# A change to a kernel

A Trainium2 kernel in Tile. Each change is traced through the code before it is run; then its result is given, and at the end why.

## The inputs

From the reference program:

~~~python
D_MODEL = 2048
BATCH = 1
SEQ = 512
DEPTH = 1
BRANCH_WIDTH = 1024
N_BRANCH = 3
A_HEADS = 8
A_KV_HEADS = 2
A_HEAD_DIM = 128
A_WIDTH = A_HEADS * A_HEAD_DIM
IDX_HEADS = 16
IDX_DIM = 64
TOPK_MAX = 256
IDX_SCALE = (IDX_DIM ** -0.5) * (IDX_HEADS ** -0.5)
A_SCALE = A_HEAD_DIM ** -0.5
B_HEADS = 8
B_Q_RANK = 512
B_KV_RANK = 256
B_NOPE = 128
B_ROPE = 64
B_QK_DIM = B_NOPE + B_ROPE
B_V = 128
B_WIDTH = B_HEADS * B_V
B_SCALE = B_QK_DIM ** -0.5
ROPE_THETA = 10000.0
N_MEM = 256
C_HEADS = 4
C_HEAD_DIM = 256
C_WIDTH = C_HEADS * C_HEAD_DIM
C_SCALE = C_HEAD_DIM ** -0.5
REL_BUCKETS = 32
REL_MAX_DIST = 128
Q_BLOCK = 128
EPS = 1e-6
IN_SIZES = (
    A_WIDTH,
    A_KV_HEADS * A_HEAD_DIM,
    A_KV_HEADS * A_HEAD_DIM,
    A_WIDTH,
    IDX_HEADS * IDX_DIM,
    IDX_DIM,
    IDX_HEADS,
    B_Q_RANK,
    B_KV_RANK,
    B_ROPE,
    B_WIDTH,
    C_WIDTH,
    C_WIDTH,
    N_BRANCH * D_MODEL,
)
IN_WIDTH = int(sum(IN_SIZES))
_drawn_inputs = setup_inputs
def setup_inputs(seed: int = 0) -> dict:
    key = jax.random.key(seed)
    ks = jax.random.split(key, 24)
    f32 = jnp.float32
    def nrm(k, shape, fan_in):
        return jax.random.normal(k, shape, f32) * (fan_in ** -0.5)
    def gain(k, shape):
        return 1.0 + 0.02 * jax.random.normal(k, shape, f32)
    x = jax.random.normal(ks[0], (BATCH, SEQ, D_MODEL), f32)
    mem = jax.random.normal(ks[1], (BATCH, N_MEM, D_MODEL), f32)
    positions = jnp.broadcast_to(jnp.arange(SEQ, dtype=jnp.int32)[None, :], (BATCH, SEQ))
    rel_bias = 0.5 * jax.random.normal(ks[2], (REL_BUCKETS, A_HEADS), f32)
    return {
        "x": x,
        "mem": mem,
        "positions": positions,
        "rel_bias": rel_bias,
        "norm_g": gain(ks[3], (DEPTH, D_MODEL)),
        "mem_norm_g": gain(ks[4], (DEPTH, D_MODEL)),
        "w_in": nrm(ks[5], (DEPTH, D_MODEL, IN_WIDTH), D_MODEL),
        "a_q_norm_g": gain(ks[6], (DEPTH, A_HEAD_DIM)),
        "a_k_norm_g": gain(ks[7], (DEPTH, A_HEAD_DIM)),
        "b_q_lat_norm_g": gain(ks[8], (DEPTH, B_Q_RANK)),
        "b_kv_lat_norm_g": gain(ks[9], (DEPTH, B_KV_RANK)),
        "w_b_uq": nrm(ks[10], (DEPTH, B_Q_RANK, B_HEADS * B_QK_DIM), B_Q_RANK),
        "w_b_ukv": nrm(ks[11], (DEPTH, B_KV_RANK, B_HEADS * (B_NOPE + B_V)), B_KV_RANK),
        "b_q_norm_g": gain(ks[12], (DEPTH, B_QK_DIM)),
        "b_k_norm_g": gain(ks[13], (DEPTH, B_QK_DIM)),
        "w_mem_kv": nrm(ks[14], (DEPTH, D_MODEL, 2 * C_WIDTH), D_MODEL),
        "c_q_norm_g": gain(ks[15], (DEPTH, C_HEAD_DIM)),
        "c_k_norm_g": gain(ks[16], (DEPTH, C_HEAD_DIM)),
        "w_branch": nrm(ks[17], (DEPTH, N_BRANCH, BRANCH_WIDTH, D_MODEL), BRANCH_WIDTH),
        "w_out": nrm(ks[18], (DEPTH, D_MODEL, D_MODEL), D_MODEL),
    }
def setup_inputs(seed=0):
    import zlib
    import numpy as np
    out = dict(_drawn_inputs(seed))
    spreads = {}
    factors = {'norm_g': 8.0,
     'mem_norm_g': 8.0,
     'a_q_norm_g': 8.0,
     'a_k_norm_g': 8.0,
     'b_q_lat_norm_g': 8.0,
     'b_kv_lat_norm_g': 8.0,
     'b_q_norm_g': 8.0,
     'b_k_norm_g': 8.0,
     'c_q_norm_g': 8.0,
     'c_k_norm_g': 8.0}
    for name, (base, spread) in spreads.items():
        noise = np.random.default_rng([zlib.crc32(name.encode()), seed]).standard_normal(out[name].shape)
        drawn = base * np.exp(spread * noise) if base else spread * noise
        out[name] = __import__('jax').numpy.asarray(drawn.astype(out[name].dtype))
    for name, factor in factors.items():
        out[name] = (out[name] * factor).astype(out[name].dtype)
    return out
~~~

## The kernel

This version passes the check below. Parts that the changes do not touch are left out, as marked.

~~~python
import math
from contextlib import ExitStack, contextmanager
import numpy as np
import concourse.bass as bass
import concourse.tile as tile
from concourse import mybir
from concourse._compat import with_exitstack
F32 = mybir.dt.float32
F32R = mybir.dt.float32r
BF = mybir.dt.bfloat16
I32 = mybir.dt.int32
AF = mybir.ActivationFunctionType
# ... lines 13 to 60 left out
        self.wrote, self.read = {}, {}
# ... lines 62 to 147 left out
        self.plan.read[t.tensor.name] = {"slot": self.free(tag, bufs)}
# ... lines 149 to 174 left out
class Free(Ring):
# ... lines 176 to 179 left out
    def bank(self, shape):
        r = min(self.rings, key=lambda r: r.next_free())
# ... lines 182 to 203 left out
class Kern:
    LOOK = 3
# ... lines 206 to 282 left out
    def stream(self):
# ... lines 284 to 293 left out
        for ji, jb in enumerate(jobs):
            jb["lids"] = []
            for r in jb["raws"]:
# ... lines 297 to 302 left out
                elif jb["c"].get("early"):
                    tag = "wraw" if ji % 7 < 3 else "mraw"
# ... lines 305 to 331 left out
                    nc.sync.dma_start(r, l["src"]())
                raw[st["nload"]] = r
                st["nload"] += 1
                most -= 1
        def done(*ids):
            for i in ids:
                loads[i]["done"] = True
                raw.pop(i)
            load_some(99)
        def new_pair():
            return [self.wp.tile([P, 2, 512], F32R, name=n, tag=n, bufs=4) for n in ("whi", "wlo")]
        def flush():
            while st["lo"]:
                st["lo"].pop(0)["f"]()
        def tick():
            for x in st["lo"]:
                x["wait"] -= 1
            if st["lo"] and st["lo"][0]["wait"] <= 0:
                flush()
        self.tick = tick
        def halves(jb, src, w, ids=(), now=False):
            h, l = new_pair()
            h, l = h[:, :, :w], l[:, :, :w]
            nc.scalar.activation(h, src, AF.Copy)
            flush()
            jb["hl"] = (h, l)
            def low():
                tt(l, src, h, op=OP.subtract)
                done(*ids)
            st["lo"].append(dict(f=low, wait=1 if "kp" in jb["c"] else 2, job=st["nprep"]))
            if now:
                flush()
        def prep(jb):
            c, w = jb["c"], jb["cols"]
            if "kp" not in c or jb["ready"]:
                i, = jb["lids"]
                halves(jb, raw[i][:, :, :w], w, [i])
                return
            g, sh, p, kb = jb["g"], jb["sh"], jb["p"], jb["kb"]
            if p == "P1":
                g["ids"] = jb["lids"]
                g["11"], g["12"], g["22"] = [raw[i][:, :, :w] for i in jb["lids"]]
                halves(jb, g["11"], w, now=True)
                tt(g["11"], g["12"], g["11"], op=OP.subtract)
            elif p == "P5":
                if kb == 0:
                    sh["T2"] = self.gp.tile([P, c["kp"], 512], F32, name="T2", tag="t2")
                tt(sh["T2"][:, 2 * kb:2 * kb + 2, :w], g["22"], g["11"], op=OP.subtract)
                halves(jb, g["11"], w, g["ids"][:1])
            elif p == "P6":
                tt(g["12"], g["22"], g["12"], op=OP.subtract)
                done(g["ids"][2])
                halves(jb, sh["T2"][:, 2 * kb:2 * kb + 2, :w], w)
                self.flags.add("P6 made")
            elif p == "P7":
                halves(jb, g["12"], w, g["ids"][1:2])
            elif p == "P2":
                g["ids"] = jb["lids"]
                g["21"], g["22"] = [raw[i][:, :, :w] for i in jb["lids"]]
                t2 = sh["T2"][:, 2 * kb:2 * kb + 2, :w]
                tt(t2, g["21"], t2, op=OP.subtract)
                halves(jb, g["21"], w, g["ids"][:1])
            elif p == "P4":
                halves(jb, sh["T2"][:, 2 * kb:2 * kb + 2, :w], w)
            else:
                halves(jb, g["22"], w, g["ids"][1:2])
        def prep_upto(n):
            while st["nprep"] < min(n, len(jobs)):
                jb = jobs[st["nprep"]]
                if "kp" in jb["c"] and not jb["ready"] and not {"hops", "%s made" % jb["p"]} & self.flags:
                    return
                load_some(99)
                prep(jb)
                st["nprep"] += 1
        for f in self.first_loads:
            f()
            load_some(1)
        yield "boot"
        def wait(need):
            return any(n and n not in self.flags for n in (need if isinstance(need, tuple) else (need,)))
# ... lines 412 to 420 stand in the diff
            need = c["need"]
            if callable(need):
                need = need(jb["p"], jb["kb"]) if strassen else need(jb["k"])
            while wait(need) or jb["first"] and wait(c.get("start")):
                yield "stall"
            if st["lo"] and st["lo"][0]["job"] <= ji:
                flush()
            wh, wl = jb["hl"]
            if strassen:
                sets, kb, p = jb["sh"], jb["kb"], jb["p"]
                if jb["first"]:
                    if c.get("pre") and p == "P1":
                        c["pre"]()
                    ring = (self.pg, self.pn)[(self.turn + (p in ("P6", "P7"))) % 2]
                    sets[p] = [ring.bank([P, 512]) for _ in range(2)]
                    if p == "P7":
                        self.turn += 1
                banks = sets[dict(P2="P1", P4="P7", P3="P5").get(p, p)]
                fresh = p in ("P1", "P6", "P7", "P5")
                op = c["ops"][p]
                for t in range(2):
                    for kk in range(2):
                        k = 2 * kb + kk
                        for x, (a, b) in enumerate(((0, wh), (0, wl), (1, wh))):
                            mm(banks[t][:, :jb["cols"]], op(a, k, t), b[:, kk], start=fresh and k == 0 and x == 0,
                               stop=jb["last"] and kk == 1 and x == 2, skip_group_check=True)
                        if jb["ready"] and kk == 0:
                            yield
                    if jb["last"]:
                        c["sinks"](p, t, sets)
                    if t == 0:
                        yield
                jb.pop("hl")
                if ji + 1 < len(jobs) and jobs[ji + 1].get("c") is not c:
                    self.flags.add("strassen %d" % self.chunks.index(c))
                yield
                continue
            if jb["first"]:
                if c.get("pre"):
                    c["pre"]()
                ring = c.get("ring") or self.pg
                ring = ring() if callable(ring) else ring
                c["ps"] = [ring.bank([P, 512]) for _ in range(c["nb"])]
            acts = [c["act"](jb["k"] + kk) for kk in range(2)]
            self.backlog = self.CLEAR if jb["last"] and "gates" in self.flags else self.BACKLOG
            order = [(kk, b) for kk in range(2) for b in range(c["nb"])]
            if jb["first"] or jb["last"]:
                order.sort(key=lambda x: x[1])
            if ji == 0:
                for x, (a, w) in enumerate(((0, wh), (1, wh), (0, wl))):
                    for kk, b in order:
                        mm(c["ps"][b], acts[kk][a][:, b * P:(b + 1) * P], w[:, kk], start=kk == x == 0, stop=False)
                        yield
                jb.pop("hl")
                continue
            for kk, b in order:
                k = jb["k"] + kk
                ah, al = acts[kk]
                s, e = k == 0, k == c["nk"] - 1
                p = c["ps"][b]
                if c["mode"] == "tm":
                    n = c["cols"]
                    sl = slice(b * P, (b + 1) * P)
                    mm(p[:, :n], ah[:, sl], wh[:, kk, :n], start=s, stop=False)
                    mm(p[:, :n], ah[:, sl], wl[:, kk, :n], start=False, stop=False)
                    mm(p[:, :n], al[:, sl], wh[:, kk, :n], start=False, stop=e)
                else:
                    m = min(P, c["cols"] - b * P)
                    sl = slice(b * P, b * P + m)
                    mm(p[:m], wh[:, kk, sl], ah, start=s, stop=False)
                    mm(p[:m], wh[:, kk, sl], al, start=False, stop=False)
                    mm(p[:m], wl[:, kk, sl], ah, start=False, stop=e)
                if e:
                    c["evac"](b, p)
                if (kk, b) == order[-1]:
                    jb.pop("hl")
                    if c.get("post") and e:
                        c["post"]()
                yield
    SLACK = (500.0, 300.0)
# ... lines 501 to 512 left out
    def run(self, main, threads):
# ... lines 514 to 544 left out
        for r in main:
            if r == "boot":
# ... lines 547 to 581 left out
    def small_loads(self):
        nc, A, cp = self.nc, self.A, self.cp
        self.cst = cp.tile([P, 33], F32, name="cst")
        nc.gpsimd.dma_start(self.cst, A["consts"])
        def col(name, src, n):
            t = cp.tile([P, n], F32, name=name)
            nc.gpsimd.dma_start(t, src.rearrange("o (n p) -> p (o n)", p=P),)
            return t
        self.g_x = col("g_x", A["norm_g"], KT)
        self.g_aq = col("g_aq", A["a_q_norm_g"], 1)
        self.g_ak = col("g_ak", A["a_k_norm_g"], 1)
        self.g_bl = col("g_bl", A["b_q_lat_norm_g"], 4)
        self.g_bk = col("g_bk", A["b_kv_lat_norm_g"], 2)
        self.g_bqn = col("g_bqn", A["b_q_norm_g"][:, :P], 1)
        self.g_bkn = col("g_bkn", A["b_k_norm_g"][:, :P], 1)
        self.g_cq = col("g_cq", A["c_q_norm_g"], 2)
        self.g_ck = col("g_ck", A["c_k_norm_g"], 2)
        self.g_bqr = cp.tile([P, 64], F32, name="g_bqr")
        nc.gpsimd.dma_start(self.g_bqr, A["b_q_norm_g"][:, P:].to_broadcast([P, 64]))
        self.g_bkr = cp.tile([P, 64], F32, name="g_bkr")
        nc.gpsimd.dma_start(self.g_bkr, A["b_k_norm_g"][:, P:].to_broadcast([P, 64]))
    def rotary_tables(self, pool):
        nc, A, cp = self.nc, self.A, self.cp
        pos = A["positions"]
        pi = pool.tile([P, NT], I32, name="pos_i")
        nc.gpsimd.dma_start(pi, pos.rearrange("o (n p) -> p (o n)", p=P))
        pf = pool.tile([P, NT], F32, name="pos_f")
        nc.vector.tensor_copy(pf, pi)
        n = NT * 32
        ang = pool.tile([P, NT, 32], F32, name="ang")
        nc.vector.tensor_tensor(ang, bc(pf, [P, NT, 32], 2), bc(self.cst[:, 1:33], [P, NT, 32], 1),
                                op=OP.mult)
        k = pool.tile([P, NT, 32], F32, name="rk")
        kh = pool.tile([P, NT, 32], F32, name="rkh")
        kl = pool.tile([P, NT, 32], F32, name="rkl")
        M = 12582912.0
        nc.vector.tensor_scalar(k, ang, 1.0 / (2 * math.pi), M, op0=OP.mult, op1=OP.add)
        nc.vector.tensor_scalar(k, k, M, None, op0=OP.subtract)
        nc.vector.tensor_scalar(kh, k, M * 4096.0, M * 4096.0, op0=OP.add, op1=OP.subtract)
        nc.vector.tensor_tensor(kl, k, kh, op=OP.subtract)
        two_pi = 2 * math.pi
        c1 = float(np.float32(round(two_pi * 2 ** 9) / 2 ** 9))
        c2 = float(np.float32(round((two_pi - c1) * 2 ** 21) / 2 ** 21))
        c3 = float(np.float32(two_pi - c1 - c2))
        r = ang
        for c in (c1, c2, c3):
            for kk in (kh, kl):
                nc.vector.scalar_tensor_tensor(r, kk, -c, r, op0=OP.mult, op1=OP.add)
        pi_f = float(np.nextafter(np.float32(math.pi), np.float32(0)))
        nc.vector.tensor_scalar(r, r, pi_f, -pi_f, op0=OP.min, op1=OP.max)
        self.sin = cp.tile([P, NT, 32], F32, name="sin")
        self.cos = cp.tile([P, NT, 32], F32, name="cos")
        nc.scalar.activation(self.sin, r, AF.Sin)
        nc.vector.tensor_scalar(k, r, -1.0, None, op0=OP.mult)
        nc.vector.tensor_tensor(k, r, k, op=OP.max)
        nc.vector.tensor_scalar(k, k, -1.0, math.pi / 2, op0=OP.mult, op1=OP.add)
        nc.scalar.activation(self.cos, k, AF.Sin)
    def sum_squares(self, pool, xs, dst):
        nc = self.nc
        junk = pool.tile([P, 1024], BF, name="junk", tag="junk")
        parts = pool.tile([P, 4], F32, name="parts", tag="parts", bufs=2)
        for i, x in enumerate(xs):
            nc.scalar.activation(junk[:, :x.shape[1]], x, AF.Square, accum_out=parts[:, i:i + 1])
            yield
            yield
        nc.vector.tensor_reduce(dst, parts[:, :len(xs)], axis=AX.X, op=OP.add)
    def turn_tokens(self, n, src, half, gain, name, boot=False):
        nc = self.nc
        per = 4 // n
        prev = None
        def finish():
            k0, pt = prev
            ks = range(k0, k0 + per)
            ps = [pt[:, k - k0].rearrange("p a b -> p (a b)") for k in ks]
            for k, x in zip(ks, ps):
                nc.scalar.activation(half(k)[0], x, AF.Copy, scale=gain[:, k:k + 1])
            for k, x in zip(ks, ps):
                nc.vector.scalar_tensor_tensor(half(k)[1], x, gain[:, k:k + 1], half(k)[0], op0=OP.mult,
                                               op1=OP.subtract)
                self.flags.add("%s%d" % (name, k))
# ... lines 662 to 669 stand in the diff
                nc.tensor.transpose(pt[:, k - k0, t], x, self.ident)
            if prev:
# ... lines 672 to 685 stand in the diff
        yield from self.turn_tokens(2, lambda t, k: (xs[k // 4][:, t, k % 4 * P:(k % 4 + 1) * P], xs[k // 4]),
                                    lambda k: (hi[:, k], lo[:, k]), self.g_m, "mem", True)
        self.flags.add("mem")
        ss = pool.tile([P, 2], F32, name="m_ss")
        v = pool.tile([P, 2], F32, name="m_v")
        for t in range(2):
            yield from self.sum_squares(pool, [x[:, t] for x in xs], ss[:, t:t + 1])
        yield
        nc.vector.tensor_scalar(v, ss, 1.0 / D, EPS, op0=OP.mult, op1=OP.add)
        self.rsqrt(pool, self.mem_rs, v, 2)
    def x_thread(self, pool):
        nc = self.nc
        src = self.A["x"][0]
        yield "mem"
        xs = []
        ss = pool.tile([P, NT], F32, name="x_ss")
        rs = pool.tile([P, NT], F32, name="x_rs")
        v = pool.tile([P, NT], F32, name="x_v")
        for t in range(NT):
            xs.append([])
            for q in range(2):
                x = pool.tile([P, 1024], F32, name="px", tag="px", bufs=8)
                nc.sync.dma_start(x, src[t * P:(t + 1) * P, q * 1024:(q + 1) * 1024])
                xs[t].append(x)
                for _ in range(self.REST):
                    yield
        self.small_loads()
        for t in range(NT):
            yield xs[t]
            yield from self.sum_squares(pool, xs[t], ss[:, t:t + 1])
        yield [ss]
        nc.vector.tensor_scalar(v, ss, 1.0 / D, EPS, op0=OP.mult, op1=OP.add)
        self.rsqrt(pool, rs, v, NT)
        for t in range(NT):
            for x in xs[t]:
                nc.vector.tensor_scalar(x, x, rs[:, t:t + 1], None, op0=OP.mult)
                yield
        yield from self.turn_tokens(NT, lambda t, k: (xs[t][k // 8][:, k % 8 * P:(k % 8 + 1) * P], xs[t][k // 8]),
                                    self.act_h, self.g_x, "x")
        self.flags.add("x")
        self.rotary_tables(pool)
        yield "iq0 begun"
        self.open_gates()
    def spill_tile(self, key, nb, cols):
        t = self.dp.tile([P, nb, cols], F32, name="sp_" + key)
        self.sp[key] = t
        return t
    def stage(self):
        return self.wp.tile([P, 2, 512], F32, name="stage", tag="ev", bufs=4)
    def to_dram(self, key, nb, cols, scale=None, sums=()):
        nc = self.nc
        dt = self.spill_tile(key, nb, cols)
        box = {}
        def evac(b, p):
            if b % 2 == 0:
                box["st"] = self.stage()
            st = box["st"]
            src, dst = p[:, :cols], st[:, b % 2, :cols]
            sc = 1.0 if scale is None else scale()[:, b:b + 1]
            if b % 2 == 0:
                nc.scalar.activation(dst, src, AF.Copy, scale=sc)
            else:
                if scale is None:
                    nc.vector.tensor_copy(dst, src)
                else:
                    nc.vector.tensor_scalar(dst, src, sc, None, op0=OP.mult)
                nc.gpsimd.dma_start(dt[:, b - 1:b + 1], st[:, :, :cols])
            if b == nb - 1:
                self.flags.add(key)
            def squares():
                for c0, c1, d in sums:
                    junk = self.wp.tile([P, 512], BF, name="junk", tag="junk")
                    nc.scalar.activation(junk[:, :c1 - c0], st[:, b % 2, c0:c1], AF.Square, accum_out=d(b))
                if b == nb - 1:
                    self.flags.add(key + " sums")
            if sums:
                self.defer(squares, b == nb - 1)
        return evac
    def silu_to_dram(self, key):
        nc = self.nc
        dt = self.spill_tile(key, 4, 512)
        box = {}
        def evac(b, p):
            if b % 2 == 0:
                box["st"] = self.stage()
            st = box["st"][:, b % 2]
            nc.scalar.activation(st, p, AF.Tanh, scale=0.5)
            nc.vector.scalar_tensor_tensor(st, st, 1.0, p, op0=OP.add, op1=OP.mult)
            if b % 2:
                nc.gpsimd.dma_start(dt[:, b - 1:b + 1], box["st"])
        return evac
    def latent_thread(self):
        nc = self.nc
        yield "gates"
        for i, (key, n, gain, (hi, lo)) in enumerate((("bcq", 512, self.g_bl, self.cqT),
                                                      ("bckv", 256, self.g_bk, self.ckT))):
            yield key + " sums"
            rs = self.lp.tile([P, NT], F32, name="l_rs", tag="l_rs")
            v = self.lp.tile([P, NT], F32, name="l_v", tag="l_v")
            ss = self.l_ss[:, i]
            for half in range(n // 256):
                raw = self.lp.tile([P, NT, 256], F32, name="lraw", tag="lraw")
                nc.gpsimd.dma_start(raw, self.sp[key][:, :, half * 256:half * 256 + 256])
                if half == 0:
                    yield [ss]
                    nc.vector.tensor_scalar(v, ss, 1.0 / n, EPS, op0=OP.mult, op1=OP.add)
                    self.rsqrt(self.lp, rs, v, NT)
                yield [raw]
                nc.vector.tensor_tensor(raw, raw, bc(rs, [P, NT, 256], 2), op=OP.mult)
# ... lines 795 to 802 left out
            self.flags.add(key + "T")
# ... lines 804 to 847 left out
    def c_thread(self):
        nc = self.nc
        yield "ipool"
        with self.slots("cpool") as pool:
# ... lines 852 to 862 left out
            yield "cq1 sums"
# ... lines 864 to 869 left out
            for h in range(4):
                c, j = divmod(h, 2)
                rs = rs_c[:, h]
                yield [q, k, v]
                nc.vector.tensor_tensor(k, k, bc(rs[:, 4:6], [P, 2, 256], 2), op=OP.mult)
# ... lines 875 to 898 left out
                self.c_now = (pool, rs, c, j, qh, ql, kh, kl)
# ... lines 900 to 912 left out
    def c_part(self, t2):
        nc = self.nc
        for h in range(4):
            yield "c%d" % h
            pool, rs, c, j, qh, ql, kh, kl = self.c_now
# ... lines 918 to 935 left out
            yield from self.softmax(pool, [(pr[:, i], pg[:, i]) for i in range(2)], rs[:, 2 * t2:2 * t2 + 2],
# ... lines 937 to 964 left out
    def b_thread(self):
# ... lines 966 to 970 left out
        with self.slots("bpool", side="right") as pool:
# ... lines 972 to 984 left out
            yield "ukv3 sums"
# ... lines 986 to 991 left out
            for h in range(8):
                rs = rs_b[:, h]
# ... lines 994 to 996 left out
                nc.vector.tensor_tensor(kv[:, :, :P], kv[:, :, :P], bc(rs[:, 4:], [P, NT, P], 2), op=OP.mult)
                nc.vector.tensor_tensor(qk[:, :, 1], self.kpe, bc(rs[:, 4:], [P, NT, 64], 2), op=OP.mult)
# ... lines 999 to 1033 left out
                self.b_now = (pool, rs, qh, ql, kh, kl, qs, rh, rl)
# ... lines 1035 to 1051 left out
    def b_part(self, x):
# ... lines 1053 to 1056 left out
        for h in range(8):
            yield "b%d" % h
            pool, rs, qh, ql, kh, kl, qs, rh, rl = self.b_now
# ... lines 1060 to 1077 left out
            yield from self.softmax(pool, blocks, rs[:, tiles[0]:tiles[-1] + 1], "b%d_" % x, True, pg)
# ... lines 1079 to 1123 left out
    def idx_thread(self, apre, kpool):
        nc = self.nc
        yield "gates"
        with self.slots("ipool") as pool:
# ... lines 1128 to 1154 left out
            def finish(pd, t, hs):
                S = (t + 1) * P
                n = len(hs)
                r = pool.tile([P, 512], F32, name="i_r", tag="i_r")
                nc.scalar.activation(r[:, :n * S], pd[:, :n * S], AF.Relu)
                self.pm.release(pd)
                yield [r]
                for i, h in enumerate(hs):
                    x = r[:, i * S:(i + 1) * S]
                    if h == 0:
                        nc.vector.tensor_scalar(sc[t], x, iw[:, t, 0:1], None, op0=OP.mult)
                    else:
                        nc.vector.scalar_tensor_tensor(sc[t], x, iw[:, t, h:h + 1], sc[t], op0=OP.mult, op1=OP.add)
            for hp in range(8):
# ... lines 1169 to 1188 left out
                for t, hs in ((1, (0, 1)), (2, (0,)), (2, (1,)), (3, (0,)), (3, (1,))):
# ... lines 1190 to 1197 left out
                    yield from finish(pd, t, [2 * hp + a for a in hs])
# ... lines 1199 to 1237 left out
    def a_prepare(self):
# ... lines 1239 to 1278 left out
        rs = pool.tile([P, NT, 10], F32, name="a_rs")
# ... lines 1280 to 1287 left out
        self.rsqrt(pool, rs.rearrange("p a b -> p (a b)"), vv.rearrange("p a b -> p (a b)"), NT * 10)
        nc.vector.tensor_scalar(rs[:, :, :8], rs[:, :, :8], A_SCALE, None, op0=OP.mult)
        self.a_rs = rs
        for g in range(2):
            kk = akv[:, :, g * P:(g + 1) * P]
            nc.vector.tensor_tensor(kk, kk, bc(rs[:, :, 8 + g], [P, NT, P], 2), op=OP.mult)
# ... lines 1294 to 1313 left out
        def add(pb, b, jq):
            js = slice(jq * 8, jq * 8 + 8)
            bs = slice(b * P, (b + 1) * P)
            m = self.mask[t][:, bs].rearrange("p (s g) -> p s g", s=4)[:, :, js]
            m = bc(m, [P, 4, 4, 8], 1)
            dst = [bm[g][:, :, bs].rearrange("p h (s g) -> p h s g", s=4)[:, :, :, js] for g in range(2)]
            part = [[pb[:, :, i, 4 * g:4 * g + 4].rearrange("p g h s -> p h s g") for i in range(2)]
                    for g in range(2)]
            for g in range(2):
                nc.vector.tensor_tensor(dst[g], part[g][0], m, op=OP.add)
            for g in range(2):
                nc.vector.tensor_tensor(dst[g], part[g][1], dst[g], op=OP.add)
            self.pm.release(pb)
# ... lines 1327 to 1489 left out
    def strassen_chunk(self, w, to, final=None, done=None, tail=False, n=512):
# ... lines 1491 to 1548 left out
    def rows_chunk(self, keys, cols, sums):
        nc = self.nc
        for key in keys:
            self.spill_tile(key, NT, 512)
        left = {key: NT for key in keys}
        def done(st, i, j):
            for t in range(2):
                def squares(t=t):
                    for c0, c1, d in sums[j]:
# ... lines 1558 to 1560 left out
                    if not left[keys[j]]:
                        self.flags.add(keys[j])
                        self.flags.add(keys[j] + " sums")
# ... lines 1564 to 1567 left out
    def keys_chunk(self, win):
# ... lines 1569 to 1572 left out
        def done(st, i, j):
# ... lines 1574 to 1576 left out
            for t in range(2 if j else 0):
                def squares(t=t, last=t == 1 and not left[1]):
# ... lines 1579 to 1582 left out
                    if last:
                        self.flags.add("bckv sums")
# ... lines 1585 to 1591 left out
    def t_thread(self):
# ... lines 1593 to 1595 left out
        for c in range(2):
            b = {(i, j): self.w_out_half(i, c, j) for i in range(2) for j in range(2)}
            sums = {n: self.dp.tile([P, 2, 4, 512], F32, name="w" + n) for n in ("T1", "T2", "T3", "T4")}
            self.w_sums[c] = sums
            start = dict(T1=b[0, 0], T2=b[1, 1], T3=b[0, 1], T4=b[1, 0])
            yield "strassen %d" % (first + 4 * c)
            for n in ("T1", "T3", "T2", "T4"):
                for q in range(2):
                    nc.gpsimd.dma_start(sums[n][:, q], start[n][q])
                    yield
                    yield
            for x, adds in enumerate(([("T1", b[0, 1]), ("T3", b[1, 1])],
                                      [("T2", [sums["T1"][:, q] for q in range(2)])],
                                      [("T4", [sums["T2"][:, q] for q in range(2)])])):
                yield "strassen %d" % (first + 4 * c + 1 + x)
                for n, src in adds:
                    for q in range(2):
                        nc.gpsimd.dma_start(sums[n][:, q], src[q], accum_op=OP.add)
                        yield
                        yield
        self.flags.add("w sums")
# ... lines 1617 to 1665 left out
    def branch_chunk(self, i, n, c):
# ... lines 1667 to 1669 left out
        def get(key, tag, h, bufs):
            g = self.bp.tile([P, 2, 512], F32, name=tag, tag=tag, bufs=bufs)
            nc.gpsimd.dma_start(g, self.sp[key][:, 2 * h:2 * h + 2, cs])
# ... lines 1673 to 1691 left out
                def add():
                    nc.vector.tensor_tensor(m, box["m"][b // 2][:, b % 2], g, op=OP.add)
# ... lines 1694 to 1701 left out
        def post():
# ... lines 1703 to 1724 left out
            def sums(d):
# ... lines 1726 to 1740 left out
            for d in range(4):
                steps += [[(turn, d)]]
                if d:
                    steps[-1].append((halves, d - 1))
                    if odd and not late:
                        steps.append([(sums, d - 1)])
            steps += [[(halves, 3)]] + ([[(sums, 3)]] if odd and not late else [])
            for x, s in enumerate(steps):
                self.defer(lambda s=s: [f(d) for f, d in s], x == len(steps) - 1 and not late, 1 if odd and not late else 2)
            for d in range(4 if late else 0):
                self.defer(lambda d=d: sums(d), d == 3, 5)
# ... lines 1752 to 1822 left out
        if c == 0:
            self.first_x = lambda: (load(1), load(0))
        w = dict(P1=raw(0, 0), P2=raw(1, 0), P3=raw(1, 1), P5=ready("T1"), P6=ready("T2"), P7=ready("T3"), P4=ready("T4"))
        self.strassen(w, 8, {p: op(p) for p in PRODUCTS}, sinks, need, pre=pre)
    def build(self):
        ctx, tc, A = self.ctx, self.tc, self.A
        self.flags, self.sp, self.chunks, self.later, self.kept = set(), {}, [], [], []
        self.turn = 0
        pool = lambda n, **k: ctx.enter_context(self.slots(n, **k))
        self.cp = pool("cp", line=0)
        self.wp = pool("wp")
        hpool, hpool2 = ExitStack(), ExitStack()
        edge = ctx.enter_context(self.tc.tile_pool(name="edge", bufs=1, side="right"))
        edge.tile([P, (LINE - 32) // 4], F32, name="edge")
        self.hp = [hpool.enter_context(self.slots("hp", side="right")),
                   hpool2.enter_context(self.slots("hp2", side="right"))]
        self.dp = pool("dp", space=DRAM)
        self.pg = Ring(self.plan, ctx.enter_context(tc.tile_pool(name="pg", bufs=4, space=PSUM)), "pg", 4)
        banks = ctx.enter_context(ExitStack())
        ring = lambda n, k, hold=False: Ring(self.plan, banks.enter_context(
            tc.tile_pool(name=n, bufs=k, space=PSUM, reuse_waits="tile")), n, k, hold)
        def pair_rings():
            self.pas, self.pbs = [[ring(n + x, 1) for x in "01"] for n in ("pa", "pb")]
            self.pa, self.pb = Pair(*self.pas), Pair(*self.pbs)
        pair_rings()
        def own_rings():
            self.pm = Free([ring("pm%d" % i, 1, True) for i in range(4)])
        bpool, tpool, gpool, ppool, apre, kpool = [ExitStack() for _ in range(6)]
        def open_gates():
            spool.close()
            banks.close()
            self.pn = ring("pn", 4)
            self.gp = gpool.enter_context(self.slots("gp"))
            self.flags.add("strassen pool")
        self.open_gates = open_gates
        def close_gates():
            gpool.close()
            banks.close()
            own_rings()
            self.pers = ppool.enter_context(self.slots("pers"))
            self.mask = [self.pers.tile([P, (t + 1) * P], F32, name="mask%d" % t) for t in range(NT)]
            self.lp = lpool.enter_context(self.slots("lpool", side="right"))
            self.cqT = [self.lp.tile([P, 4, T], F32R, name="cqT%d" % i) for i in range(2)]
            self.ckT = [self.lp.tile([P, 2, T], F32R, name="ckT%d" % i) for i in range(2)]
            self.flags.add("gates")
        def close_h():
            yield "z end"
            yield "B closed"
            hpool2.close()
            self.bp = bpool.enter_context(self.slots("bp", side="right"))
            self.flags.add("bp")
        def open_tail():
            banks.close()
            self.pn = ring("pn", 4)
            ppool.close()
            self.tp = tpool.enter_context(self.slots("tp"))
        self.open_tail = open_tail
        ctx.enter_context(tc.manual_schedule())
        self.setup()
        self.mem_rs = self.cp.tile([P, 2], F32, name="mem_rs")
        self.a_ss = self.cp.tile([P, NT, 10], F32, name="a_ss")
        self.b_ss = self.cp.tile([P, 8, 8], F32, name="b_ss")
        self.c_ss = self.cp.tile([P, 4, 6], F32, name="c_ss")
        self.l_ss = self.cp.tile([P, 3, NT], F32, name="l_ss")
        self.h = [[self.hp[q // 2].tile([P, 4, T], F32R, name="h%s%d" % (x, q)) for x in "hl"] for q in range(4)]
        self.act_h = lambda k: tuple(x[:, k % 4] for x in self.h[k // 4])
        win = A["w_in"][0]
        spool = ExitStack()
        sp = spool.enter_context(self.slots("spool"))
        lpool = ExitStack()
        self.mp, self.gp, self.bp = sp, None, None
        memh = sp.tile([P, KT, NM], F32R, name="memh")
        meml = sp.tile([P, KT, NM], F32R, name="meml")
        def pre(f):
            self.chunks[-1]["pre"] = f
        def one(x, b):
            return x[:, b:b + 1]
        wm = A["w_mem_kv"][0]
        for c in range(4):
            key = ("ck0", "ck1", "cv0", "cv1")[c]
            sums = [(j * 256, j * 256 + 256, lambda b, h=2 * c + j: one(self.c_ss[:, h], 4 + b))
                    for j in range(2 if c < 2 else 0)]
            self.chunk(wm[:, c * 512:(c + 1) * 512], KT, 512, lambda k: (memh[:, k], meml[:, k]), "tm", 2,
                       self.to_dram(key, 2, 512, lambda: self.mem_rs, sums), lambda k: "mem%d" % (k + 1))
            self.chunks[-1]["early"] = True
        def z_chunk(n, c):
            col = (AZ, BZ, CZ)[n] + c * 512
            act = self.act_h
            if n == 1 and c == 1:
                act = lambda k: (k == 8 and self.flags.add("z half"), self.act_h(k))[1]
            self.chunk(win[:, col:col + 512], KT, 512, act, "fm", 4, self.silu_to_dram("s%d%d" % (n, c)))
        def iq_chunk(c):
            self.chunk(win[:, IQ + c * 512:IQ + (c + 1) * 512], KT, 512, self.act_h, "fm", 4,
                       self.to_dram("iq%d" % c, 4, 512), lambda k: "x%d" % (k + 1))
        iq_chunk(0)
        pre(lambda: self.flags.add("iq0 begun"))
        self.rows_chunk(["cq0", "cq1"], [CQ, CQ + 512], [
            [(h * 256, h * 256 + 256, lambda b, h=2 * c + h: one(self.c_ss[:, h], b)) for h in range(2)]
            for c in range(2)])
        self.rows_chunk(["bcq", "akv"], [BCQ, AK], [
            [(0, 512, lambda b: one(self.l_ss[:, 0], b))],
            [(g * P, g * P + P, lambda b, g=g: one(self.a_ss[:, b], 8 + g)) for g in range(2)]])
        self.rows_chunk(["aq0", "aq1"], [AQ, AQ + 512], [
            [(j * P, j * P + P, lambda b, h=4 * c + j: one(self.a_ss[:, b], h)) for j in range(4)] for c in range(2)])
        self.keys_chunk(win)
        for n in range(3):
            self.spill_tile("g%d" % n, NT, D)
        for n in (2, 1, 0):
            for c in range(2):
                self.gate_chunk(n, c, n == 0 and c == 1)
        z_chunk(2, 0)
        pre(close_gates)
        wu = A["w_b_uq"][0]
        for c in range(4):
            sums = [(j * 192, j * 192 + 192, lambda b, h=2 * c + j: one(self.b_ss[:, h], b)) for j in range(2)]
            self.chunk(wu[:, c * 384:(c + 1) * 384], 4, 384,
                       lambda k: (self.cqT[0][:, k], self.cqT[1][:, k]), "tm", 4,
                       self.to_dram("uq%d" % c, 4, 384, sums=sums), "bcqT")
        wk = A["w_b_ukv"][0]
        for c in range(4):
            sums = [(j * 256, j * 256 + P, lambda b, h=2 * c + j: one(self.b_ss[:, h], 4 + b)) for j in range(2)]
            self.chunk(wk[:, c * 512:(c + 1) * 512], 2, 512,
                       lambda k: (self.ckT[0][:, k], self.ckT[1][:, k]), "tm", 4,
                       self.to_dram("ukv%d" % c, 4, 512, sums=sums), "bckvT")
        for key in "ABC":
            for c in range(2):
                self.spill_tile("o%s%d" % (key, c), 4, 512)
        for n, c in ((2, 1), (0, 0), (0, 1), (1, 0), (1, 1)):
            z_chunk(n, c)
            if n == 2:
                self.chunks[-1]["start"] = "kpe"
                pre(lambda: (lpool.close(), self.flags.add("latents done")))
        self.chunks[-1]["post"] = lambda: self.flags.add("z end")
        for i in range(2):
            self.spill_tile("m%d" % i, NT, D)
        for i, n in enumerate((2, 1, 0)):
            for c in range(4):
                self.branch_chunk(i, n, c)
        self.m_ops, self.m_sum = {}, {}
        for c in range(2):
            self.out_chunk(c)
        self.g_m = self.cp.tile([P, KT], F32, name="g_m")
        g_rows = self.cp.tile([KT, P], F32, name="g_rows")
        self.mem_in = [sp.tile([P, 2, 512], F32, name="px", tag="px", bufs=8) for _ in range(4)]
        src = A["mem"][0].rearrange("(t p) d -> p t d", p=P)
        load = self.nc.sync.dma_start
        def mem_load(a, b):
            q = a // 512
            load(self.mem_in[q][:, :, a - q * 512:b - q * 512], src[:, :, a:b])
        def first():
            mem_load(0, 256)
            self.nc.scalar.dma_start(g_rows, A["mem_norm_g"].rearrange("o (n p) -> (o n) p", p=P))
        def gains():
            pt = self.pb.bank([P, KT])
            self.nc.tensor.transpose(pt, g_rows, self.ident[:KT, :KT])
            self.nc.scalar.activation(self.g_m, pt, AF.Copy)
        self.first_loads = [first, lambda: mem_load(256, 512), lambda: mem_load(512, 1024),
                            lambda: mem_load(1024, 1536), lambda: mem_load(1536, 2048), gains]
        self.run(self.stream(), [
            self.mem_thread(sp, memh, meml), self.x_thread(sp), self.latent_thread(), self.kpe_thread(), self.c_thread(), self.c_part(0), self.c_part(1), self.b_part(0), self.b_part(1), self.b_part(2), self.b_thread(), self.a_thread(0), self.a_thread(1), self.a_bias_thread(apre, kpool), self.idx_thread(apre, kpool), self.h_ops_thread(), self.t_thread(), self.u_thread(), close_h()])
        tpool.close()
        bpool.close()
        hpool.close()
@with_exitstack
def hybrid_block_kernel(ctx: ExitStack, tc: tile.TileContext, A, out):
    Kern(ctx, tc, A, out).build()
_INS = ["x", "mem", "positions", "rel_bias", "norm_g", "mem_norm_g", "w_in", "a_q_norm_g", "a_k_norm_g",
# ... lines 1990 to 2004 left out
~~~

## The check

Each version is built for the chip and then run in the instruction-level simulator with its race detector on. The run must end, and the outputs must be finite and agree with the reference within bounds. A version can fail by a data race, a semaphore race, a deadlock, NaN or inf, wrong values, a read of memory that it has not written, or a refusal by the build. The simulator fills memory that was never written with NaN and refuses most reads of bytes that still belong to an earlier tile. Tile gives a tile its slot at its first write; tiles of one tag take their slots in the order in which the code first writes them, while other ready work may be reordered; a deadlock over slots is found when the kernel is built.

## Change 1, to the kernel above

~~~diff
--- before.py
+++ after.py
@@ -412,9 +412,9 @@
         for ji, jb in enumerate(jobs):
             c = jb["c"]
             strassen = "kp" in c
-            prep_upto(ji + 1 + min(self.LOOK, max(ji - 1, 0)))
-            if ji:
-                self.flags.add("second block")
+            prep_upto(ji + 1 + min(self.LOOK, ji))
+            if ji < 3:
+                self.flags.add("job %d" % ji)
             while st["nprep"] <= ji:
                 yield "stall"
                 prep_upto(ji + 1)
@@ -662,8 +662,8 @@
         for i, k0 in enumerate(range(0, KT, per)):
             ring = (self.pa, self.pb)[i % 2]
             blocks = [(k, t) + src(t, k) for k in range(k0, k0 + per) for t in range(n)]
-            if boot and i == 2:
-                yield "second block"
+            if boot and i > 1:
+                yield "job %d" % min(i // 2, 2)
             yield [x[3] for x in blocks] + [ring]
             pt = ring.bank([P, per, n, P])
             for k, t, x, _ in blocks:
@@ -672,14 +672,15 @@
                 yield [prev[1]]
                 finish()
             prev = (k0, pt)
-            if boot and i < 2:
+            if boot:
                 if i == 0:
                     self.idle(self.WARM[1])
                 yield [pt]
                 finish()
                 prev = None
-        yield [prev[1]]
-        finish()
+        if prev:
+            yield [prev[1]]
+            finish()
     def mem_thread(self, pool, hi, lo):
         nc = self.nc
         xs = self.mem_in
@@ -693,6 +694,7 @@
         yield
         nc.vector.tensor_scalar(v, ss, 1.0 / D, EPS, op0=OP.mult, op1=OP.add)
         self.rsqrt(pool, self.mem_rs, v, 2)
+        self.flags.add("mem rs")
     def x_thread(self, pool):
         nc = self.nc
         src = self.A["x"][0]
@@ -1903,7 +1905,7 @@
             sums = [(j * 256, j * 256 + 256, lambda b, h=2 * c + j: one(self.c_ss[:, h], 4 + b))
                     for j in range(2 if c < 2 else 0)]
             self.chunk(wm[:, c * 512:(c + 1) * 512], KT, 512, lambda k: (memh[:, k], meml[:, k]), "tm", 2,
-                       self.to_dram(key, 2, 512, lambda: self.mem_rs, sums), lambda k: "mem%d" % (k + 1))
+                       self.to_dram(key, 2, 512, lambda: self.mem_rs, sums), lambda k: ("mem%d" % (k + 1), "mem rs" if k == 14 else None))
             self.chunks[-1]["early"] = True
         def z_chunk(n, c):
             col = (AZ, BZ, CZ)[n] + c * 512
~~~

### Trace

**Step 1. The hunks in order.**
- Hunk 1 (`stream`): look-ahead `min(self.LOOK, max(ji - 1, 0))` becomes `min(self.LOOK, ji)`. The flag "second block" becomes "job 0", "job 1", "job 2". Touches tags `whi`, `wlo`, the raw weight slots, and the ACT and DVE order.
- Hunk 2 (`turn_tokens`): the boot wait at `i == 2` becomes a wait at every `i > 1`.
- Hunk 3: in boot mode every block is finished at once and `prev` is cleared; the trailing `finish()` is guarded. Touches the PSUM rings `pa`, `pb`.
- Hunk 4: `mem_thread` sets "mem rs" after `rsqrt`.
- Hunk 5: `need` of the four `w_mem_kv` chunks becomes a tuple whose second member is "mem rs" at k = 14.

**Step 2. Look-ahead counts.** With `LOOK = 3`, the old target of `prep_upto` for ji = 0,1,2,3,4 was 1,2,4,6,8. The new one is 1,3,5,7,8. From ji = 4 on the two agree.

Do four `whi`/`wlo` slots suffice? Job n takes slot n mod 4.
- ji = 1: jobs 1 and 2 are prepared, in fresh slots 1 and 2.
- ji = 2: jobs 3 and 4. Job 4 takes slot 0, whose readers are job 0's matmuls and, for `whi`, job 0's `low`, all emitted before ji became 2.
- ji = 3: jobs 5 and 6 take slots 1 and 2, whose readers, jobs 1 and 2, are emitted.
- Middle, ji = 10: job 13 takes slot 1, that of job 9, already emitted.

In general the furthest job, ji + 3, reuses the slot of job ji - 1. No `whi` write waits on a matmul emitted later.

**Step 3. The deferred low halves.** `halves` calls `flush()` before appending its own `low`. At ji = 1, preparing job 2 therefore emits job 1's `low`, leaving job 2's pending. At ji = 2, preparing job 4 emits job 3's. Before job ji multiplies, `if st["lo"] and st["lo"][0]["job"] <= ji: flush()` covers the rest: `wlo` of job ji is written in code order before `wl` is read. The first writes of `wlo` also stay in job order. Each `low` reads its raw tile before `done(*ids)` pops it, so no raw slot is reloaded ahead of its reader in the code.

**Step 4. Can the new flag waits close a cycle?** For the memory, `n = 2`, so `per = 2`, and with KT = 16 there are eight blocks, i = 0..7, k0 = 0,2,...,14. Block i sets mem(2i) and mem(2i+1). Job ji of chunk 0 has k = 2·ji and needs mem(2·ji+1), which block ji sets.
- i = 0, 1: no flag wait. Jobs 0 and 1 can run.
- i = 2: `min(2 // 2, 2)` = 1, "job 1", set when ji = 1 begins. That needs only job 0 emitted, hence block 0.
- i = 3: "job 1" again.
- i = 4, 5: "job 2", set when ji = 2 begins, which needs job 1, hence block 1.
- i = 6: min(3, 2) = 2; i = 7: the same.

Only jobs 0, 1, 2 are named and `if ji < 3` sets exactly these. The set comes before the stall on `need`, so job 2 waiting for mem5 has already let block 4 go, and block 2 depended on "job 1" alone. The order is acyclic. Whether a left-out line still waits for "second block" cannot be seen; no printed one does.

**Step 5. The boot path with `prev = None`.** Each block sets `prev = (k0, pt)`, yields `[pt]`, runs `finish()` and clears `prev`. `finish` reads `prev` through the enclosing scope at call time, so it sees the current block. At the top of the next trip `if prev:` is false, so no block is finished twice. After i = 7, `if prev:` skips the tail, where an unguarded `prev[1]` would have indexed None. All 16 pairs of `hi`, `lo` columns are still written, k = 14 and 15 by the finish inside trip 7.

In the x call `boot` is False, `prev` holds the last block, and the tail runs as before. `self.idle(self.WARM[1])` remains under `i == 0`.

**Step 6. PSUM of the transposes.** Blocks alternate `pa` and `pb`. A bank's readers, the ACT copy and the DVE subtraction, are now emitted before the next block's transposes rather than one block later. That only brings the release forward in code order, so no transposition can wait for a finish that stands behind it. Evacuation and matmuls go to `pg`, separate banks. Tile orders ACT and DVE on one bank; the two reads of `x` in `finish` are unchanged.

**Step 7. The tuple.** `wait` iterates a tuple and tests `n and n not in self.flags`, so None is harmless. `need` is callable, and without "kp" in the chunk it is called as `need(jb["k"])`. Jobs carry two k each, so k runs 0,2,...,14 and 14 is hit exactly on job 7 of each chunk. "mem15" is set in block 7.

**Step 8. Who sets "mem rs", and can it be withheld?** After "mem", `mem_thread` runs two `sum_squares` (bare yields) and `rsqrt`. None waits on a flag of the stream. Does a stalled stream still advance threads over bare yields? `run` is largely left out, but such stalls are likely served. `open_gates` waits for "iq0 begun", far later than job 7.

The purpose closes too: `to_dram` reads `self.mem_rs` in `evac` at k = 15, inside job 7. With the tuple, the write of `mem_rs` always precedes that read in the code, even though the memory thread now moves later.

**Step 9. A queue cycle through the `px` slots?** `mem_in` holds four of eight; the eight x tiles need four back. The fifth x load on the sync queue waits for the last ACT square of the first `mem_in` tile, and the next three for those of the others. Weight loads sit on that same queue. Could an ACT `halves` whose load stands behind the x load precede those squares on ACT? While job 7 is held by "mem rs", preparation reaches at most job 10. The tag line `ji % 7 < 3` suggests seven raw slots, so job 10's load follows job 3's `low`. That `low` is emitted at ji = 2 inside `prep_upto(5)`, before the flag "job 2" is set, hence before blocks 4 to 7, "mem", and any x load. The new gate thus bounds the stream, and the loads needed stand ahead of the x loads. The exact load conditions are left out.

**Step 10. Values.** Operands, start/stop flags and order within each accumulation group are untouched; `mem_rs` and the halves hold the same numbers. No tile grows.

**Step 11. Weighing.** No fault is found. The riskiest new access is the early `whi` write of job 4 at ji = 2 into slot 0, closed by job 0's `low` and matmuls standing earlier in the stream. Next is the read of `mem_rs`, closed by `self.flags.add("mem rs")` after `rsqrt`. What remains is a hidden user of "second block" or a queue cycle in left-out lines. The forecast is a pass.

Verdict before the run: it passes the check (chance of passing: 85 in 100).

### Result

The version passed the check. It also gave the right result on a Trainium2 chip.

## Why change 1 passed

A near version read memory that it had not written, or went out of bounds:

~~~text
RuntimeError: Attempt to read data for sbuf tensor mem_rs_135 (id: 13) accessed memory that's uninitialized
~~~

From that version to this one:

~~~diff
--- before.py
+++ after.py
@@ -413,6 +413,6 @@
             c = jb["c"]
             strassen = "kp" in c
-            prep_upto(ji + 1 + min(self.LOOK, max(ji - (ji > 1), 0)))
-            if ji < 4:
+            prep_upto(ji + 1 + min(self.LOOK, ji))
+            if ji < 3:
                 self.flags.add("job %d" % ji)
             while st["nprep"] <= ji:
@@ -664,5 +664,5 @@
             blocks = [(k, t) + src(t, k) for k in range(k0, k0 + per) for t in range(n)]
             if boot and i > 1:
-                yield "job %d" % min(i // 2, 3)
+                yield "job %d" % min(i // 2, 2)
             yield [x[3] for x in blocks] + [ring]
             pt = ring.bank([P, per, n, P])
@@ -695,4 +695,5 @@
         nc.vector.tensor_scalar(v, ss, 1.0 / D, EPS, op0=OP.mult, op1=OP.add)
         self.rsqrt(pool, self.mem_rs, v, 2)
+        self.flags.add("mem rs")
     def x_thread(self, pool):
         nc = self.nc
@@ -1905,5 +1906,5 @@
                     for j in range(2 if c < 2 else 0)]
             self.chunk(wm[:, c * 512:(c + 1) * 512], KT, 512, lambda k: (memh[:, k], meml[:, k]), "tm", 2,
-                       self.to_dram(key, 2, 512, lambda: self.mem_rs, sums), lambda k: "mem%d" % (k + 1))
+                       self.to_dram(key, 2, 512, lambda: self.mem_rs, sums), lambda k: ("mem%d" % (k + 1), "mem rs" if k == 14 else None))
             self.chunks[-1]["early"] = True
         def z_chunk(n, c):
~~~

The place most likely to break is the read of `mem_rs`. `to_dram` scales each evacuated bank by `scale()[:, b:b + 1]`, with `scale` giving `self.mem_rs`, and `evac` runs when k reaches `c["nk"] - 1`, that is 15, inside the job with k = 14. `mem_thread` writes `mem_rs` only in its `rsqrt`, which stands after "mem" and two `sum_squares`. The old need, `"mem%d" % (k + 1)`, asks only for the transposed columns, so nothing in it puts that write before the evacuation in code order. Tile derives dependencies from the order in which the code issues accesses; a read issued first has no writer to wait for.

The near version had that old need, and its run stopped with "sbuf tensor mem_rs_135 (id: 13) accessed memory that's uninitialized". This version adds `self.flags.add("mem rs")` after `self.rsqrt(pool, self.mem_rs, v, 2)` and the tuple need `"mem rs" if k == 14 else None`; `wait` tests every member, so the last job of each such chunk stalls until the write is issued. The near version also differs in look-ahead and job flags. These change the pace of the two threads, but they put no order between the write and the read, and the message names the tensor that the new flag guards. The rule comes from the code and the message.

The trace in hindsight. Step 8 decided it: "the write of `mem_rs` always precedes that read in the code". Steps 2 and 4 recount correctly: targets 1, 3, 5, 7, 8 against 1, 2, 4, 6, 8, and flags job 1 for the blocks i = 2 and 3, job 2 for i = 4 to 7. 

Step 8's claim that `run` serves bare yields during a stall, and step 9's seven raw slots, rested on left-out lines. The result settles that this version has no deadlock, and that no left-out wait on "second block" blocks it. The trace did not say that the old need, which the kernel above has too, left the read unguarded by any flag; the near run shows what that can lead to.

To carry over. When a change moves the pace of one emission thread against another, check for each tile passed between them that its write still comes before the reader in code order, for example by a flag set after its write that gates the reader; a flag set before that write (here "mem15") does not cover it.
